# A change to a kernel

A Trainium2 kernel in raw Bass. Each change is traced through the code before it is run; then its result is given, and at the end why.

## The inputs

From the reference program:

~~~python
D_MODEL = 1024
BATCH = 1
SEQ = 1024
DEPTH = 1
DEC_BATCH = 8
DEC_SEQ = 4
PAST_LEN = 2048
PAGE_SIZE = 128
HEAD_DIM = 64
A_HEADS = 8
A_WIDTH = A_HEADS * HEAD_DIM
B_HEADS = 8
B_KV_HEADS = 2
B_GROUP = B_HEADS // B_KV_HEADS
B_WIDTH = B_HEADS * HEAD_DIM
B_KV_WIDTH = B_KV_HEADS * HEAD_DIM
MIX_WIDTH = A_WIDTH + B_WIDTH
DECAY_LORA = 64
ICLR_LORA = 64
GATE_LORA = 128
SHIFT_W = 3 * A_WIDTH + DECAY_LORA + ICLR_LORA + GATE_LORA
IN_W = SHIFT_W + B_WIDTH + 2 * B_KV_WIDTH
WINDOW = 128
ATTN_BLOCK = 128
N_GROUPS = 4
EXPERTS_PER_GROUP = 4
N_EXPERTS = N_GROUPS * EXPERTS_PER_GROUP
TOP_K_INNER = 2
EXPERT_FF = 512
MOE_BLOCK = 128
RMS_EPS = 1e-6
LNX_EPS = 64e-5
DECAY_OFFSET = 0.5
kernel_name = "hymba_rwkv7_swa_sink_hiermoe_step"
~~~

The reference program's inputs, by name, type and shape:

~~~text
x_prompt: float32 [1, 1024, 1024]
x_sample: float32 [8, 4, 1024]
state_rwkv: float32 [1, 8, 8, 64, 64]
state_shift: float32 [1, 8, 1792]
cache_win_k: float32 [1, 8, 128, 2, 64]
cache_win_v: float32 [1, 8, 128, 2, 64]
norm_mix_g: float32 [1, 1024]
w_in: float32 [1, 1024, 2560]
mu_shift: float32 [1, 1792]
w_decay0: float32 [1, 512]
w_decay_up: float32 [1, 64, 512]
w_iclr0: float32 [1, 512]
w_iclr_up: float32 [1, 64, 512]
w_gate_up: float32 [1, 128, 512]
k_k: float32 [1, 512]
k_a: float32 [1, 512]
r_k: float32 [1, 8, 64]
lnx_g: float32 [1, 512]
lnx_b: float32 [1, 512]
attn_sink: float32 [1, 8]
attn_norm_g: float32 [1, 512]
w_out: float32 [1, 1024, 1024]
norm_ffn_g: float32 [1, 1024]
w_route_group: float32 [1, 1024, 4]
b_route_group: float32 [1, 4]
w_route_expert: float32 [1, 1024, 16]
b_route_expert: float32 [1, 16]
w_exp_gate: float32 [1, 16, 1024, 512]
w_exp_up: float32 [1, 16, 1024, 512]
w_exp_down: float32 [1, 16, 512, 1024]
norm_final_g: float32 [1024]
~~~

## The kernel

This version passes the check below. Parts that the changes do not touch are left out, as marked.

~~~python
import numpy as np
import concourse.bass as bass
from concourse import mybir
from contextlib import ExitStack
F32 = mybir.dt.float32
I32 = mybir.dt.int32
U8 = mybir.dt.uint8
ALU = mybir.AluOpType
ACT = mybir.ActivationFunctionType
AX = mybir.AxisListType
P = 128
D = 1024
KB = D // P
# ... lines 14 to 17 left out
HD = 64
# ... lines 19 to 31 left out
W = 1 + SEQ + DB * (DT + 1)
# ... lines 33 to 41 left out
LV = 6
CH = 64
NC = SEQ // CH
NB_ = 2
JB = NT // NB_
# ... lines 47 to 58 left out
rt_ps rt_act rt_dve r_eye rl_ps rl_ok rc_ps rc_ok rg_ps rg_ok ru_ps ru_ok rx_ps rx_ok rxt_ps rxt_ok rm_ps rm_ok
rra_ps re_ok rs_ps rs_ok ryl_ps ryl_ok rsc_ps rsb_ok ryy_ps ry_ok sf_ps sf_ok
# ... lines 61 to 66 left out
def constants():
# ... lines 68 to 71 left out
    r, k = i % CH, np.arange(CH)
    m64 = np.concatenate([r[:, None] < k[None, :], r[:, None] <= k[None, :]], axis=1) * 1.0
    eye64 = np.tile(np.eye(HD), (2, 1))
# ... lines 75 to 78 left out
    table = np.concatenate([ident, head_ones, head_ones / HD, strict, m64, eye64, ones, iota, tokid, tokid < TOK, -(TOK + i[:, None]), -4 * (TOK + P + i[:, None] % 32), i[:, None] // 32], axis=1)
    levels = []
    for lv in range(LV):
        m = 1 << lv
        low = (k[:, None] // (2 * m) == k[None, :] // (2 * m)) & (k[:, None] % (2 * m) >= m) & (k[None, :] % (2 * m) < m)
        levels += [np.tile(low, (2, 1)), np.tile(low.T, (2, 1))]
# ... lines 85 to 98 left out
    same = (i[:, None] % 32 == i[None, :] % 32) * 1.0
# ... lines 100 to 103 left out
TABLE = ["ident", "head_ones", "head_mean", "strict", "m64", "eye64", "ones", "iota", "tokid", "valid", "spareA", "spareB", "quarter"]
TABLE_W = dict(ident=P, head_ones=P, head_mean=P, strict=P, m64=P, eye64=HD, ones=P, iota=CAP, tokid=NT + 1, valid=NT + 1, spareA=1, spareB=1, quarter=1)
VECS = ["norm_mix_g", "mu_shift", "w_decay0", "w_iclr0", "k_k", "k_a", "r_k", "lnx_g", "lnx_b", "attn_norm_g"]
VEC_ROWS = [8, 14, 4, 4, 4, 4, 4, 4, 4, 4]
def program(nc, i, o):
    ctx = ExitStack()
    with ctx:
# ... lines 111 to 115 left out
        at, T = 0, {}
        for n in TABLE:
            T[n] = table[:, at:at + TABLE_W[n]]
            at += TABLE_W[n]
        ident = T["ident"]
        level = sb("level", [P, 2 * LV * CH], U8)
        vecs = sb("vecs", [P, sum(VEC_ROWS)])
        at, V = 0, {}
# ... lines 124 to 135 left out
        def part(at, n):
            assert at + n <= ARENA, (at, n)
            return arena[:, at:at + n]
# ... lines 139 to 143 left out
        WR0 = HT0 + KB * W
        T0 = WR0 + 3 * D
        KN0 = T0 + 5 * W1
        SH0 = KN0 + 9 * W1
        wr = part(WR0, 3 * D).rearrange("p (s b c) -> p s b c", s=3, b=KB)
# ... lines 149 to 152 left out
        levelf = part(KN0 + P, 2 * LV * CH)
# ... lines 154 to 188 left out
        C0 = HT0 + 3 * W1
        D_ = {}
        for n, a in (("Vt", C0), ("Bt", C0 + 1024), ("ZG", C0 + 2048), ("TT", C0 + 4096), ("LB", WR0), ("LK", WR0 + 2048), ("M", WR0 + 4096)):
            D_[n] = part(a, 2048 if n in ("ZG", "LB", "LK", "M") else 1024)
        assert C0 + 5120 <= WR0
        Kt = pT[:, LORA, 0:1024].rearrange("p (b j c) -> p b j c", b=NB_, j=JB)
        Vt, Bt = (D_[n].rearrange("p (b j c) -> p b j c", b=NB_, j=JB) for n in ("Vt", "Bt"))
        ZG, M, LB, LK = (D_[n].rearrange("p (b u j c) -> p b u j c", b=NB_, u=2, j=JB) for n in ("ZG", "M", "LB", "LK"))
        TT = D_["TT"].rearrange("p (b h t) -> p b h t", b=NB_, h=2 * JB)
        TLU = D_["M"].rearrange("p (b a h t) -> p b a h t", b=NB_, a=2, h=2 * JB)
        TL, U = TLU[:, :, 0], TLU[:, :, 1]
        so1 = sb("so1", [HD, P])
        Sout = [part(C0 + 5120, P)[0:HD], so1[:, :], D_["TT"][0:HD, 0:P], D_["TT"][0:HD, P:2 * P]]
        shout2 = part(SH0 + DT * 6 * HD, 2 * P)[0:1 + DB, :]
        sst = part(WR0 + 6144, 2048).rearrange("p (v k) -> p v k", v=HD // 2)
        assert WR0 + 8192 <= KN0
# ... lines 205 to 219 left out
        wo8 = part(WR0 + 6144, 8 * D).rearrange("p (b n) -> p b n", b=8)
# ... lines 221 to 227 left out
        sqj2 = part(WR0 + D, D)
        sqj3 = part(F0 + 8192 + D, D)
        h2T = part(VM0 + 2 * D, 2 * D).rearrange("p (s b t) -> p s b t", s=2, b=KB)
        gffn = part(WR0, D)
# ... lines 232 to 299 left out
        same = T["strict"]
# ... lines 301 to 303 left out
        ps = ctx.enter_context(nc.psum_tensor("ps", [P, 8, 512], F32))
# ... lines 305 to 322 left out
        def row(h):
            return slice(h % 2 * HD, (h % 2 + 1) * HD)
        def chunk(c):
            return slice(c * CH, (c + 1) * CH)
        def nth(hp, b, lv, levels):
            return NB_ * levels * hp + NB_ * (lv - 1) + b + 1
        def z_of(hp):
            return pT[:, K_(hp), 1:1 + SEQ]
# ... lines 331 to 336 left out
        def by_chunk(ap, b):
            return ap[:, b * JB * P:(b + 1) * JB * P].rearrange("p (j e t) -> p e j t", j=JB, e=2)
# ... lines 339 to 343 left out
        def _(sp):
# ... lines 345 to 395 left out
            for gp in range(GRP // 2):
                sp.dma_start(sinkb[:, 4 * gp:4 * gp + 4].rearrange("p (v n) -> p v n", v=BKV), i["attn_sink"].rearrange("o (v g n) -> o g v n", v=BKV, n=2)[:, gp].to_broadcast([P, BKV, 2])).then_inc(s["bias_in"], 16)
            for kv in range(BKV):
                sp.dma_start(sinks[:, kv:kv + 1], sink[kv * GRP:(kv + 1) * GRP][:, None, None].to_broadcast([GRP, NS, 1])).then_inc(s["bias_in"], 16)
# ... lines 400 to 462 left out
            sp.wait_ge(s["ryl_ok"], NB_ * HP)
            sp.dma_start(gffn, i["norm_ffn_g"].to_broadcast([P, D])).then_inc(s["g_in"], 16)
            sp.dma_start(wr20[:, :, 0:NG], i["w_route_group"][0].rearrange("(b p) n -> p b n", p=P)).then_inc(s["g_in"], 16)
            sp.dma_start(wr20[:, :, NG:NG + NE], i["w_route_expert"][0].rearrange("(b p) n -> p b n", p=P)).then_inc(s["g_in"], 16)
            sp.dma_start(rbias[:, 0:NG], i["b_route_group"].to_broadcast([P, NG])).then_inc(s["g_in"], 16)
            sp.dma_start(rbias[:, NG:NG + NE], i["b_route_expert"].to_broadcast([P, NE])).then_inc(s["g_in"], 16)
# ... lines 469 to 479 left out
            sp.dma_start(gfin, i["norm_final_g"][None, :].to_broadcast([P, D])).then_inc(s["shift_in"], 16)
# ... lines 481 to 501 left out
            def one_round(r, later):
# ... lines 503 to 507 left out
                for e in range(2, NE):
# ... lines 509 to 519 left out
                    if e == 2:
                        sp.dma_start(same, i["c_same"]).then_inc(s["x0"], 16)
                        for j in range(TQ):
                            sp.dma_start(gq[j * XB:(j + 1) * XB, :], i["norm_final_g"][None, j * TD:(j + 1) * TD].to_broadcast([XB, TD])).then_inc(s["x0"], 16)
# ... lines 524 to 551 left out
        def _(pe):
# ... lines 553 to 605 left out
            def kk_norm(hp):
                pe.wait_ge(s["kk_sq"], hp + 1)
                pe.wait_ge(s["gates_ok"], 2 * hp + 2)
                for g, (a, m) in enumerate(G3B):
                    last = pe.matmul(ps[:, 2 + g, 0:m], T["head_ones"], tD[:, a:a + m], start=True, stop=True)
                last.then_inc(s["kk_ps"], 1)
            def bonus(hp):
                pe.wait_ge(s["bonus_in"], hp + 1)
                for g, (a, m) in enumerate(G3B):
                    last = pe.matmul(ps[:, 5 + g, 0:m], T["head_ones"], tB[:, a:a + m], start=True, stop=True)
# ... lines 616 to 663 left out
            def a_out(u):
# ... lines 665 to 668 left out
                first = 0 if t else 1
                for k in range(first, 2):
                    for kv in range(BKV):
                        last = pe.matmul(ps[kv * HD:(kv + 1) * HD, 6, 2 * gp * P:2 * (gp + 1) * P], vtok[:, t - 1 + k, kv * HD:(kv + 1) * HD],
                                         pt[:, gp, 2 * kv:2 * kv + 2, k, :], start=(k == first), stop=(k == 1))
# ... lines 674 to 748 left out
            QUAD = ((0, 0), (1, 1), (0, 1), (1, 0))
            SQUARE = ((0, 0), (1, 0), (0, 1), (1, 1))
            SWAP = ((0, 0), (0, 1), (1, 1), (1, 0))
            def r_turn(hp, b):
# ... lines 753 to 761 left out
                for n, src in enumerate((v_of(hp), z_of(hp), KBT[hp], NBT[hp])):
# ... lines 763 to 765 left out
            def r_left(hp, b):
                m = 2 * hp + b
                for n, L in enumerate((NBT, KBT)):
                    pe.wait_ge(s["rt_act"], 2 * m + n + 1)
                    pe.wait_ge(s["rt_dve"], 2 * m + n + 1)
                    for j in range(JB):
                        for e, u in QUAD:
                            ct = chunk(2 * (JB * b + j) + e)
                            last = pe.matmul(ps[row(e), 4 * b + 2 * n + u, j * P:(j + 1) * P], L[hp][row(u), ct], zr_of(hp)[row(u), :, ct],
                                             start=True, stop=True)
                    last.then_inc(s["rl_ps"], 1)
            def r_cross(hp, b):
                m = 2 * hp + b
                pe.wait_ge(s["rl_ok"], 4 * m + 2)
                for j in range(JB):
                    for e, u in QUAD:
                        ct = chunk(2 * (JB * b + j) + e)
                        last = pe.matmul(ps[row(e), 4 * b + u, j * CH:(j + 1) * CH], z_of(hp)[row(u), ct], NBT[hp][row(u), ct], start=True, stop=True)
                last.then_inc(s["rc_ps"], 1)
            def r_gain(hp, b):
                m = 2 * hp + b
                pe.wait_ge(s["rl_ok"], 4 * m + 4)
                for j in range(JB):
                    for e, u in SQUARE:
                        last = pe.matmul(ps[row(e ^ u), 4 * b + 2 + u, j * CH:(j + 1) * CH], LK[row(e), b, u, j, 0:CH], Vt[row(e), b, j, row(u)],
                                         start=True, stop=True)
                last.then_inc(s["rg_ps"], 1)
            def r_u(hp, b, lv):
                m = 2 * hp + b
                if lv == 1:
                    pe.wait_ge(s["rc_ok"], m + 1)
                else:
                    pe.wait_ge(s["rx_ok"], nth(hp, b, lv - 1, LV - 2))
                for j in range(JB):
                    for e, u in SQUARE:
                        last = pe.matmul(ps[row(e ^ u), 4 * b + u, j * CH:(j + 1) * CH], LB[row(e), b, u, j, 0:CH], TL[row(e), b, JB * u + j, :],
                                         start=True, stop=True)
                last.then_inc(s["ru_ps"], 1)
            def r_x(hp, b, lv):
                pe.wait_ge(s["ru_ok"], nth(hp, b, lv, LV - 1))
                if lv > 1:
                    pe.wait_ge(s["rxt_ok"], nth(hp, b, lv - 1, LV - 1))
                for j in range(JB):
                    for e, u in SWAP:
                        r, h = row(e ^ u), JB * u + j
                        last = pe.matmul(ps[row(e), 4 * b + u, (JB + j) * CH:(JB + j + 1) * CH], TT[r, b, h, :], U[r, b, h, :], start=True, stop=True)
                last.then_inc(s["rx_ps"], 1)
            def r_xt(hp, b, lv):
                m = 2 * hp + b
                if lv == 1:
                    pe.wait_ge(s["rg_ok"], m + 1)
                if lv == LV - 1:
                    pe.wait_ge(s["ru_ok"], nth(hp, b, lv, LV - 1))
                    pe.wait_ge(s["rxt_ok"], nth(hp, b, lv - 1, LV - 1))
                for h in range(2 * JB):
                    for e in range(2):
                        last = pe.matmul(ps[row(e), 4 * b + 2, h * CH:(h + 1) * CH], U[row(e), b, h, :], TT[row(e), b, h, :], start=True, stop=True)
                last.then_inc(s["rxt_ps"], 1)
            def r_m(hp, b):
                m = 2 * hp + b
                pe.wait_ge(s["rg_ok"], m + 1)
                pe.wait_ge(s["rxt_ok"], nth(hp, b, LV - 1, LV - 1))
                for j in range(JB):
                    for e, u in SWAP:
                        r = row(e ^ u)
                        last = pe.matmul(ps[row(e), 4 * b + u, j * P:(j + 1) * P], TT[r, b, JB * u + j, :], ZG[r, b, u, j, :], start=True, stop=True)
                last.then_inc(s["rm_ps"], 1)
            def r_ra(hp, b):
                m = 2 * hp + b
                pe.wait_ge(s["rm_ok"], 2 * m + 2)
                if hp:
                    pe.wait_ge(s["ry_ok"], hp)
                else:
                    pe.wait_ge(s["f_mx"], 1)
                for j in range(JB):
                    for e, u in QUAD:
                        pe.matmul(ps[row(u), 4 * b + 2 + e, j * CH:(j + 1) * CH], M[row(e), b, u, j, 0:HD], LB[row(e), b, u, j, CH:],
                                  start=True, stop=True)
                    for e, u in QUAD:
                        last = pe.matmul(ps[row(u), 4 * b + 2 + e, (JB + j) * CH:(JB + j + 1) * CH], M[row(e), b, u, j, 0:HD], Bt[row(e), b, j, row(u)],
                                         start=True, stop=True)
                last.then_inc(s["rra_ps"], 1)
            def r_s(hp, b):
                for j in range(JB):
                    for e, u in QUAD:
                        pe.matmul(ps[row(u), 4 * b + e, j * CH:(j + 1) * CH], Kt[row(e), b, j, row(u)], Vt[row(e), b, j, row(u)],
                                  start=True, stop=False, skip_group_check=True)
                    for e, u in QUAD:
                        last = pe.matmul(ps[row(u), 4 * b + e, j * CH:(j + 1) * CH], Bt[row(e), b, j, row(u)], M[row(e), b, u, j, HD:],
                                         start=False, stop=True, skip_group_check=True)
                last.then_inc(s["rs_ps"], 1)
            def r_local(hp, b):
                m = 2 * hp + b
                pe.wait_ge(s["re_ok"], 2 * m + 2)
                for j in range(JB):
                    for e, u in QUAD:
                        pe.matmul(ps[row(u), 4 * b + 2 + e, j * CH:(j + 1) * CH], Vt[row(e), b, j, row(u)], LK[row(e), b, u, j, CH:],
                                  start=True, stop=False, skip_group_check=True)
                    for e, u in QUAD:
                        last = pe.matmul(ps[row(u), 4 * b + 2 + e, j * CH:(j + 1) * CH], M[row(e), b, u, j, HD:], LB[row(e), b, u, j, CH:],
                                         start=False, stop=True, skip_group_check=True)
                last.then_inc(s["ryl_ps"], 1)
            def r_step(hp, c):
                if c == 1:
                    pe.wait_ge(s["rs_ok"], 2 * hp + 2)
                    pe.wait_ge(s["re_ok"], 4 * hp + 4)
                    if hp + 1 < HP:
                        pe.wait_ge(s["rg_ok"], 2 * hp + 4)
                    else:
                        pe.wait_ge(s["ryl_ok"], 2 * HP)
                else:
                    pe.wait_ge(s["rsb_ok"], (NC - 1) * hp + c - 1)
                for u in range(2):
                    last = pe.matmul(ps[row(u), 7, 0:HD], z_of(hp)[row(u), chunk(c)], NBT[hp][row(u), chunk(c - 1)], start=True, stop=True)
                last.then_inc(s["rsc_ps"], 1)
            def r_read(hp):
                pe.wait_ge(s["rsb_ok"], (NC - 1) * (hp + 1))
                if hp == 0:
                    pe.wait_ge(s["ptail_ok"], HP + 1)
                else:
                    pe.wait_ge(s["f_mx"], 2 + 2 * hp)
                for c in range(1, NC):
                    for u in range(2):
                        last = pe.matmul(ps[row(u), 3 + c % 2 * 4, c // 2 * CH:(c // 2 + 1) * CH], NBT[hp][row(u), chunk(c - 1)], r_of(hp)[row(u), chunk(c)],
                                         start=True, stop=True)
                last.then_inc(s["ryy_ps"], 1)
            def b_sums(n):
                pe.wait_ge(s["f_sq"], n + 1)
                if n == 0:
                    pe.wait_ge(s["rg_ok"], 1)
                elif n == 2:
                    pe.wait_ge(s["f_mx"], 1)
                    pe.wait_ge(s["rg_ok"], 3)
                for g in range(2):
                    last = pe.matmul(ps[:, 3, :], T["ones"], osq[:, g, :], start=(n % 2 == 0 and g == 0), stop=(n % 2 == 1 and g == 1))
# ... lines 901 to 907 left out
            def sf_turn(h, bank):
                pe.wait_ge(s["rsb_ok"], (NC - 1) * (h + 1))
                if h < HP - 2:
                    pe.wait_ge(s["rg_ok"], 2 * (h + 2) + 1)
                pe.transpose(ps[0:HD, bank, 0:P], NBT[h][:, chunk(NC - 1)], ident).then_inc(s["sf_ps"], 1)
            def g_mean(h, p, bank):
# ... lines 914 to 918 left out
                pe.matmul(ps[:, bank, :], T["head_mean"], YT[h][:, piece(p)], start=True, stop=True).then_inc(s["f_mean"], 1)
            def g_var(h, p, bank):
                pe.wait_ge(s["f_sq"], 4 + 2 * h + p + 1)
                if h < HP - 2:
                    pe.wait_ge(s["f_yc"], 2 * h + 2) if p == 0 else pe.wait_ge(s["f_mx"], 2 + 2 * h + 1)
                pe.matmul(ps[:, bank, :], T["head_mean"], gsq[:, piece(p)], start=True, stop=True).then_inc(s["f_var"], 1)
            def g_gate(h, p, bank):
                pe.wait_ge(s["lora_act"], 2)
                if h < HP - 1:
                    pe.wait_ge(s["f_sc"], 2 * h + p + 1)
                else:
                    pe.wait_ge(s["f_yc"], 2 * h + 2) if p == 0 else pe.wait_ge(s["f_sc"], 2 * h + 1)
                pe.matmul(ps[:, bank, :], wgate[:, h * P:(h + 1) * P], sgd[:, piece(p)], start=True, stop=True).then_inc(s["f_gate"], 1)
            def y_turn():
                pe.wait_ge(s["sy_in"], 16 * DB)
                for hp in range(HP):
                    last = pe.transpose(ps[:, 6, hp * NS:(hp + 1) * NS], yrow[:, hp * P:(hp + 1) * P], ident[0:NS, 0:NS])
                last.then_inc(s["fs_pe"], 1)
            def y_mean():
                pe.wait_ge(s["fs_act"], 1)
                pe.matmul(ps[:, 6, 0:P], T["head_mean"], yS.rearrange("p h t -> p (h t)"), start=True, stop=True).then_inc(s["fs_pe"], 1)
            def y_var():
                pe.wait_ge(s["fs_act"], 2)
                pe.matmul(ps[:, 6, 0:P], T["head_mean"], gsqS, start=True, stop=True)
                for g in range(GRP):
                    pe.matmul(ps[:, 6, P:P + NS], T["ones"], osqS[:, g * NS:(g + 1) * NS], start=(g == 0), stop=(g == GRP - 1))
                for hp in range(HP):
                    a = P + NS + hp * NS
                    last = pe.matmul(ps[:, 6, a:a + NS], wgate[:, hp * P:(hp + 1) * P], sgd[:, SEQ:W1].rearrange("p (b t) -> p b t", t=DT + 1)[:, :, 1:],
                                     start=True, stop=True)
                last.then_inc(s["fs_pe"], 1)
            pe.wait_ge(s["p_ok"], 60)
            pe.wait_ge(s["smp_ok"], 2 * HP)
            pe.wait_ge(s["ptail_ok"], HP)
            for hp in range(HP):
                for f in (r_turn, r_left, r_cross, r_gain):
                    for b in range(NB_):
                        f(hp, b)
                for lv in range(1, LV):
                    c = 3 * (lv - 1) + 1
                    h = hp - 2
                    r_u(hp, 0, lv)
                    if hp >= 2 and lv == 1:
                        sf_turn(h, 3)
                    if hp:
                        r_step(hp - 1, c)
                    r_u(hp, 1, lv)
                    if hp == 0 and lv in (2, 3):
                        b_sums(lv - 2)
                    elif hp == 1 and lv in (1, 2):
                        b_sums(lv + 1)
                    elif hp == 1 and lv == 5:
                        tail_turn()
                    elif hp >= 2:
                        if lv == 1:
                            g_mean(h, 0, 3)
                        elif lv in (2, 4):
                            g_var(h, lv // 2 - 1, 3)
                        else:
                            g_gate(h, lv // 2 - 1, 3)
                    if lv < LV - 1:
                        r_x(hp, 0, lv)
                    if hp:
                        r_step(hp - 1, c + 1)
                    r_xt(hp, 0, lv)
                    if lv < LV - 1:
                        r_x(hp, 1, lv)
                    if hp:
                        r_step(hp - 1, c + 2)
                    r_xt(hp, 1, lv)
                    if hp >= 2 and lv == 1:
                        g_mean(h, 1, 3)
                for b in range(NB_):
                    r_m(hp, b)
                if hp:
                    r_read(hp - 1)
                for f in (r_ra, r_s, r_local):
                    for b in range(NB_):
                        f(hp, b)
            def w_part(t, hf, b):
                n = toks(t)
                return pe.matmul(ps[0:n, 4 * (t % 2) + hf, :], MX[:, b, t * P:t * P + n], wo[b][:, hf * 512:(hf + 1) * 512], start=(b == 0), stop=(b == 7))
            def project(t):
                pe.wait_ge(s["g_x2"], t - 1)
                if t == NT:
                    for b in range(8):
                        for j in range(4):
                            last = pe.matmul(ps[j * NS:(j + 1) * NS, 0, 0:256], MX[:, b, SEQ:TOK], wo[b][:, j * 256:(j + 1) * 256],
                                             start=(b == 0), stop=(b == 7), tile_position=(0, j * NS))
                    last.then_inc(s["g_ps"], 1)
                    return
                for hf in range(2):
                    for b in range(8):
                        last = w_part(t, hf, b)
                last.then_inc(s["g_ps"], 1)
            for c in range(1, NC):
                r_step(HP - 1, c)
                if c == 1:
                    sf_turn(2, 3)
                    pe.wait_ge(s["wo_in"], 16 * 12)
                elif c == 2:
                    y_turn()
                elif c in (3, 4):
                    g_mean(2, c - 3, 6 - c)
                elif c == 5:
                    y_mean()
                elif c in (6, 7):
                    g_var(2, c - 6, 9 - c)
                elif c == 8:
                    y_var()
                elif c in (12, 14):
                    g_gate(2, c // 2 - 6, 9 - c // 2)
                w_part((c - 1) // 8, (c - 1) // 4 % 2, (c - 1) % 4)
            w_part(1, 1, 3)
            r_read(HP - 1)
            def later(b):
# ... lines 1035 to 1072 left out
            pe.matmul(ps[:, 6, 0:1], rt_["OHs"][:, 0:P], T["ones"][:, 0:1], start=True, stop=True).then_inc(s["r_pe"], 1)
            pe.matmul(ps[:, 7, 0:NTT * NE], T["strict"], rt_["OHs"], start=True, stop=False)
            pe.wait_ge(s["r_act"], 3)
            pe.wait_ge(s["shift_in"], 48)
            pe.matmul(ps[:, 7, 0:NTT * NE], tcol.to_broadcast([P, P]), rt_["tot"], start=False, stop=True).then_inc(s["r_pe"], 1)
            pe.matmul(ps[:, 4, 0:NTT * NE], T["ones"], rt_["OHs"], start=True, stop=True).then_inc(s["r_pe"], 1)
            def turn(g, a, first):
                pe.wait_ge(s[f"xg{a}"], 16 * g + (32 - 16 * a))
                for j in range(2):
                    if not first:
# ... lines 1083 to 1086 left out
                if not first:
# ... lines 1088 to 1092 left out
            def gate_up(g, a, first, early=lambda f: None):
# ... lines 1094 to 1096 left out
                for f in range(4):
                    early(f)
                    if not (first and f < 2):
# ... lines 1100 to 1105 left out
            def down(g, a, first):
                pe.wait_ge(s["ac_ok"], 4 * g + 4)
                for n in range(2):
                    down_half(g, a, n, first)
                down_tail(a)
            def down_half(g, a, n, first, mid=lambda: None):
                if not first:
# ... lines 1113 to 1127 left out
            def one_round(r, later):
# ... lines 1129 to 1138 left out
                two = T["eye64"][:, 0:3 * NE]
# ... lines 1140 to 1186 left out
        def _(act):
# ... lines 1188 to 1260 left out
            def a_turned(u):
                t, kv = u // BKV, u % BKV
                first = 0 if t else 1
# ... lines 1264 to 1266 left out
                act.copy(pt[:, kv, :, first:, :], ps[:, 4:6, :].rearrange("p b (h k q) -> p (b h) k q", h=2, k=2)[:, :, first:, :]).then_inc(s["pt_ok"], 1)
# ... lines 1268 to 1377 left out
            for hp in range(HP):
# ... lines 1379 to 1381 left out
                for b in range(NB_):
# ... lines 1383 to 1391 left out
                    act.copy(TL[:, b], T["eye64"][:, None, :].to_broadcast([P, 2 * JB, CH])).then_inc(s["r_eye"], 1)
                    act.copy(TT[:, b], T["eye64"][:, None, :].to_broadcast([P, 2 * JB, CH])).then_inc(s["r_eye"], 1)
                for b in range(NB_):
                    m = 2 * hp + b
                    act.wait_ge(s["rg_ps"], m + 1)
                    act.copy(ZG[:, b, :, :, HD:], ps[:, 4 * b + 2:4 * b + 4, 0:JB * CH].rearrange("p u (j c) -> p u j c", j=JB)).then_inc(s["rg_ok"], 1)
# ... lines 1398 to 1400 left out
                for lv in range(1, LV):
                    for b in range(NB_):
                        act.wait_ge(s["ru_ps"], nth(hp, b, lv, LV - 1))
                        act.copy(U[:, b].rearrange("p (u j) t -> p u (j t)", u=2), ps[:, 4 * b:4 * b + 2, 0:JB * CH]).then_inc(s["ru_ok"], 1)
# ... lines 1405 to 1424 left out
                for b in range(NB_):
                    m = 2 * hp + b
                    act.wait_ge(s["rm_ps"], m + 1)
                    for u in range(2):
                        act.copy(M[:, b, u].rearrange("p j c -> p (j c)"), ps[:, 4 * b + u, :]).then_inc(s["rm_ok"], 1)
                for b in range(NB_):
                    m = 2 * hp + b
                    act.wait_ge(s["ryl_ps"], m + 1)
                    act.copy(by_chunk(YT[hp], b), ps[:, 4 * b + 2:4 * b + 4, 0:JB * CH].rearrange("p e (j t) -> p e j t", j=JB)).then_inc(s["ryl_ok"], 1)
# ... lines 1434 to 1451 left out
            def mean_square(t):
                n = toks(t)
                act.wait_ge(s["g_x2"], t + 1)
                if t == 0:
                    act.wait_ge(s["ryl_ok"], NB_ * HP)
# ... lines 1457 to 1490 left out
            def silu(g, a, first, between=lambda f: None):
                for f in range(4):
                    act.wait_ge(s["gu_ps"], 4 * g + (f + 1))
                    if not (first and f < 2):
# ... lines 1495 to 1578 left out
        def _(dve):
# ... lines 1580 to 1597 left out
            def x_turned(t):
# ... lines 1599 to 1601 left out
                for j in range(2):
# ... lines 1603 to 1606 left out
                    if t < NT:
                        dve.tensor_tensor(dst, src, g[:, :, None].to_broadcast([P, 4, n]), ALU.mult).then_inc(s["hT_ok"], 1)
# ... lines 1609 to 1620 left out
            def prepare(hp):
# ... lines 1622 to 1630 left out
                for c in range(NT):
                    last = dve.tensor_tensor_scan(tE[:, c * P:(c + 1) * P], T["ones"], tA[:, c * P:(c + 1) * P], 0.0, ALU.mult, ALU.add)
                link(last)
                c3 = tE[:, 0:SEQ].rearrange("p (c t) -> p c t", t=CH)
                link(dve.tensor_copy(gam[:, 0, hp, :], c3[:, :, CH // 2 - 1]))
                link(dve.tensor_tensor(c3, c3, gam[:, 0, hp, :][:, :, None].to_broadcast([P, NC, CH]), ALU.subtract))
                dve.tensor_copy(gam[:, 1, hp, :], c3[:, :, CH - 1])
# ... lines 1638 to 1687 left out
            def a_norm(u):
# ... lines 1689 to 1694 left out
                dve.tensor_tensor(pn[:, :, a:], sc[:, b, :, a:], ast[:, 56 + 4 * b:60 + 4 * b][:, :, None].to_broadcast([P, GRP, 2 * P - a]), ALU.mult).then_inc(s["p_norm"], 1)
# ... lines 1696 to 1702 left out
            def s_norm():
# ... lines 1704 to 1706 left out
                dve.tensor_tensor(ssc, ssc, ast[:, 44:46][:, :, None].to_broadcast([P, 2, 160]), ALU.mult).then_inc(s["sa_dve"], 1)
# ... lines 1708 to 1719 left out
                elif k == 12:
                    s_norm()
            for hp in range(HP):
                prepare(hp)
            half = gamma[:, :, 0:NT]
            link(dve.tensor_tensor(half, gam[:, 0, :, 0:NC:2], gam[:, 1, :, 0:NC:2], ALU.add))
            link(dve.tensor_tensor(gam[:, 0, :, 1:NC:2], gam[:, 0, :, 1:NC:2], half, ALU.subtract))
            dve.tensor_tensor(gam[:, 1, :, 0:NC - 1], gam[:, 1, :, 0:NC - 1], gam[:, 0, :, 1:NC], ALU.add).then_inc(s["gam_ok"], 1)
            def lm(lv, tr, n):
                k = 2 * lv + tr
                return level[:, k * CH:(k + 1) * CH][:, None, :].to_broadcast([P, n, CH])
            m64 = T["m64"][:, None, :].to_broadcast([P, JB, P])
            def r_turned(hp, b):
                m = 2 * hp + b
                dve.wait_ge(s["rt_ps"], 4 * m + 2)
                zt = ps[:, 4 * b + 1, :].rearrange("p (j u c) -> p j u c", j=JB, u=2)
                dve.tensor_copy(ZG[:, b, 0, :, 0:HD], zt[:, :, 0])
                dve.tensor_copy(ZG[row(1), b, 1, :, 0:HD], zt[row(0), :, 1])
                dve.tensor_copy(ZG[row(0), b, 1, :, 0:HD], zt[row(1), :, 1]).then_inc(s["rt_dve"], 1)
                dve.wait_ge(s["rt_ps"], 4 * m + 4)
                dve.tensor_copy(Bt[:, b].rearrange("p j c -> p (j c)"), ps[:, 4 * b + 3, :]).then_inc(s["rt_dve"], 1)
            def r_masked(hp, b):
                m = 2 * hp + b
                dve.wait_ge(s["r_eye"], 2 * m + 2)
                dve.wait_ge(s["rl_ps"], 2 * m + 1)
                for u in range(2):
                    src = ps[:, 4 * b + u, :].rearrange("p (j c) -> p j c", j=JB)
                    dve.tensor_tensor(LB[:, b, u], src, m64, ALU.mult)
                    tt = TT[:, b, JB * u:JB * (u + 1), :]
                    if u:
                        dve.copy_predicated(tt[row(1)], lm(0, 1, JB)[row(0)], src[row(0), :, 0:CH])
                        dve.copy_predicated(tt[row(0)], lm(0, 1, JB)[row(1)], src[row(1), :, 0:CH]).then_inc(s["rl_ok"], 1)
                    else:
                        dve.copy_predicated(tt, lm(0, 1, JB), src[:, :, 0:CH]).then_inc(s["rl_ok"], 1)
                dve.wait_ge(s["rl_ps"], 2 * m + 2)
                for u in range(2):
                    dve.tensor_tensor(LK[:, b, u], ps[:, 4 * b + 2 + u, :].rearrange("p (j c) -> p j c", j=JB), m64, ALU.mult).then_inc(s["rl_ok"], 1)
            def r_crossed(hp, b):
                dve.wait_ge(s["rc_ps"], 2 * hp + b + 1)
                for u in range(2):
                    last = dve.copy_predicated(TL[:, b, JB * u:JB * (u + 1), :], lm(0, 0, JB), ps[:, 4 * b + u, 0:JB * CH].rearrange("p (j c) -> p j c", j=JB))
                last.then_inc(s["rc_ok"], 1)
            def r_x_in(hp, b, lv):
                dve.wait_ge(s["rx_ps"], nth(hp, b, lv, LV - 2))
                dve.copy_predicated(TL[:, b].rearrange("p (u j) t -> p u j t", u=2), lm(lv, 0, 2 * JB).rearrange("p (u j) t -> p u j t", u=2),
                                    ps[:, 4 * b:4 * b + 2, JB * CH:].rearrange("p u (j t) -> p u j t", t=CH)).then_inc(s["rx_ok"], 1)
            def r_xt_in(hp, b, lv):
                dve.wait_ge(s["rxt_ps"], nth(hp, b, lv, LV - 1))
                dve.copy_predicated(TT[:, b], lm(lv, 1, 2 * JB), ps[:, 4 * b + 2, :].rearrange("p (h t) -> p h t", t=CH)).then_inc(s["rxt_ok"], 1)
            def r_stepped(hp, c):
                dve.wait_ge(s["rsc_ps"], (NC - 1) * hp + c)
                st = NBT[hp][:, chunk(c)]
                dve.scalar_tensor_tensor(st, ps[:, 7, 0:HD], gamma[:, hp, c:c + 1], st, ALU.mult, ALU.add).then_inc(s["rsb_ok"], 1)
            def r_reads(hp):
                dve.wait_ge(s["ryl_ok"], 2 * hp + 2)
                dve.wait_ge(s["ryy_ps"], hp + 1)
                y = YT[hp].rearrange("p (j e t) -> p e j t", j=NT, e=2)
                for e in range(2):
                    src = ps[:, 3 + 4 * e, :].rearrange("p (j t) -> p j t", j=NT)
                    last = dve.tensor_tensor(y[:, e, 1 - e:], y[:, e, 1 - e:], src[:, 1 - e:], ALU.add)
                last.then_inc(s["ry_ok"], 1)
            def r_outer(hp, b):
                m = 2 * hp + b
                dve.wait_ge(s["rra_ps"], m + 1)
                src = ps[:, 4 * b + 2:4 * b + 4, :].rearrange("p e (a j t) -> p a e j t", a=2, j=JB)
                r = by_chunk(r_of(hp), b)
                dve.tensor_tensor(r, src[:, 0], r, ALU.add).then_inc(s["re_ok"], 1)
                dve.tensor_tensor(by_chunk(z_of(hp), b), src[:, 1], T["eye64"][:, None, None, :].to_broadcast([P, 2, JB, HD]), ALU.add).then_inc(s["re_ok"], 1)
            def r_states(hp, b):
                m = 2 * hp + b
                dve.wait_ge(s["rs_ps"], m + 1)
                g = gamma[:, hp, b * 2 * JB:(b + 1) * 2 * JB].rearrange("p (j e) -> p e j", e=2)
                dve.tensor_tensor(by_chunk(NBT[hp], b), ps[:, 4 * b:4 * b + 2, 0:JB * CH].rearrange("p e (j t) -> p e j t", j=JB),
                                  g[:, :, :, None].to_broadcast([P, 2, JB, HD]), ALU.mult).then_inc(s["rs_ok"], 1)
            def b_scale(p, half):
                dve.wait_ge(s["f_std"], p + 1)
                for g in (2 * half, 2 * half + 1):
                    x = MX[:, g, piece(p)]
                    last = dve.scalar_tensor_tensor(x, x, V["attn_norm_g"][:, g:g + 1], ps[:, 3, :], ALU.mult, ALU.mult)
                if half:
                    last.then_inc(s["f_mx"], 1)
            def g_center(h, p, bank):
                n = 2 * h + p
                y = YT[h][:, piece(p)]
                dve.wait_ge(s["f_mean"], n + 1)
                dve.tensor_tensor(y, y, ps[:, bank, :], ALU.subtract).then_inc(s["f_yc"], 1)
            def g_scale(h, p, bank):
                n = 2 * h + p
                dve.wait_ge(s["f_yc"], n + 1)
                dve.wait_ge(s["f_std"], 2 + n + 1)
                link(dve.scalar_tensor_tensor(ps[:, bank, :], YT[h][:, piece(p)], V["lnx_g"][:, h:h + 1], ps[:, bank, :], ALU.mult, ALU.mult))
                dve.scalar_tensor_tensor(MX[:, 4 + h, piece(p)], BV[h][:, piece(p)], V["lnx_b"][:, h:h + 1], ps[:, bank, :], ALU.add, ALU.add).then_inc(s["f_sc"], 1)
            def g_final(h, p, bank):
                n = 2 * h + p
                dst = MX[:, 4 + h, piece(p)]
                dve.wait_ge(s["f_sc"], n + 1)
                dve.wait_ge(s["f_gate"], n + 1)
                dve.tensor_tensor(dst, dst, ps[:, bank, :], ALU.mult).then_inc(s["f_mx"], 1)
            yall = yS.rearrange("p h t -> p (h t)")
            def y_center():
                dve.wait_ge(s["fs_pe"], 2)
                dve.tensor_tensor(yall, yall, ps[:, 6, 0:P], ALU.subtract).then_inc(s["fs_dve"], 1)
            def y_out(hp):
                dve.wait_ge(s["fs_act"], 4)
                y = yS[:, hp, :]
                link(dve.tensor_tensor(y, y, grsS[:, hp * NS:(hp + 1) * NS], ALU.mult))
                link(dve.tensor_scalar(y, y, V["lnx_g"][:, hp:hp + 1], V["lnx_b"][:, hp:hp + 1], ALU.mult, ALU.add))
                link(dve.tensor_tensor(by4(y), by4(y), sample4(BV[hp][:, SEQ:W1] if hp else bv0s), ALU.add))
            def y_final():
                for g in range(GRP):
                    dve.scalar_tensor_tensor(MX[:, g, SEQ:TOK], qs[:, g * NS:(g + 1) * NS], V["attn_norm_g"][:, g:g + 1], grsS[:, P:P + NS], ALU.mult, ALU.mult)
                dve.tensor_tensor(MX[:, 4:8, SEQ:TOK], yS[:, :, :], ps[:, 6, P + NS:2 * P + NS].rearrange("p (h t) -> p h t", h=HP), ALU.mult).then_inc(s["fs_dve"], 1)
            dve.wait_ge(s["level_ok"], 1)
            dve.wait_ge(s["gamma_ok"], 1)
            for hp in range(HP):
                for f in (r_turned, r_masked, r_crossed):
                    for b in range(NB_):
                        f(hp, b)
                if hp == 0:
                    dve.wait_ge(s["prev_ok"], 14)
                    dve.wait_ge(s["rt_ps"], 4 * NB_)
                    mix(GD, pT[:, V_(0), 0:W1]).then_inc(s["mixed"], 1)
                    dve.tensor_copy(bv0s, BV[0][:, SEQ:W1])
                h = hp - 2
                for lv in range(1, LV):
                    c = 3 * (lv - 1) + 1
                    if hp:
                        r_stepped(hp - 1, c)
                    if hp == 0 and lv >= 4:
                        b_scale(0, lv - 4)
                    elif hp == 1 and lv in (3, 4):
                        b_scale(1, lv - 3)
                    elif hp >= 2:
                        if lv == 2:
                            g_center(h, 1, 3)
                        elif lv in (3, 5):
                            g_scale(h, lv // 2 - 1, 3)
                    if lv < LV - 1:
                        r_x_in(hp, 0, lv)
                    if hp:
                        r_stepped(hp - 1, c + 1)
                    if hp >= 2:
                        if lv == 1:
                            g_center(h, 0, 3)
                        elif lv in (3, 5):
                            g_final(h, lv // 2 - 1, 3)
                    r_xt_in(hp, 0, lv)
                    if lv < LV - 1:
                        r_x_in(hp, 1, lv)
                    if hp:
                        r_stepped(hp - 1, c + 2)
                    r_xt_in(hp, 1, lv)
                if hp:
                    r_reads(hp - 1)
                for f in (r_outer, r_states):
                    for b in range(NB_):
                        f(hp, b)
            for c in range(1, NC):
                r_stepped(HP - 1, c)
                if c in (4, 5):
                    g_center(2, c - 4, 7 - c)
                elif c == 6:
                    y_center()
                elif c in (10, 11):
                    g_scale(2, c - 10, 13 - c)
                elif c in (12, 14):
                    g_final(2, c // 2 - 6, 9 - c // 2)
                if c >= 12:
                    y_out(c - 12)
            r_reads(HP - 1)
            g_center(3, 0, 2)
            g_center(3, 1, 3)
            y_final()
            g_scale(3, 0, 7)
            g_scale(3, 1, 2)
            g_final(3, 0, 3)
            g_final(3, 1, 7)
            for t in range(NTT):
                n = toks(t)
                dve.wait_ge(s["x2_in"], 16 if t < 3 else 32 if t == 3 else 64)
                dve.wait_ge(s["g_ps"], t + 1 if t < NT else NTT + 1)
                add = ps[0:n, 4 * (t % 2):4 * (t % 2) + 2, :].rearrange("p b c -> p (b c)") if t < NT else sqj2[0:n, :]
                dve.tensor_tensor(X2[0:n, t, :], X2[0:n, t, :], add, ALU.add)\
                   .then_inc(s["g_x2"], 1)
                dve.wait_ge(s["g_x2"], t + 1)
                dve.wait_ge(s["std_ok"], NTT + t + 1)
                if t == 0:
                    dve.wait_ge(s["g_in"], 16 * 5)
                if t >= 2:
                    dve.wait_ge(s["hT_ps"], 2 * NTT + 2 * (t - 1))
                    dve.wait_ge(s[f"h2o{t % 2}"], 32 * (t // 2))
                link(dve.reciprocal(stat[0:n, 20 + t:21 + t], stat[0:n, 10 + t:11 + t]))
                dve.scalar_tensor_tensor(h2[0:n, t % 2, :], X2[0:n, t, :], stat[0:n, 20 + t:21 + t], gffn[0:n, :], ALU.mult, ALU.mult).then_inc(s["h_ok"], 1)
            X = rt_
            by = lambda n, k: X[n].rearrange("p (t k) -> p t k", k=k)
            wide = lambda ap, k: ap[:, :, None].to_broadcast([P, NTT, k])
            lg = by("lg", 20)
            first4 = T["iota"][:, 0:4][:, None, :].to_broadcast([P, NTT, 4])
            def first_max(src, top, out, tmp):
# ... lines 1919 to 1926 left out
            link(dve.tensor_tensor(lg[:, 0:NT, :], ps[:, 3, 0:NT * 20].rearrange("p (t k) -> p t k", k=20), rbias[:, None, :].to_broadcast([P, NT, 20]), ALU.add))
# ... lines 1928 to 1934 left out
            link(dve.tensor_tensor(pr, le, by("ohg", 4)[:, :, :, None].to_broadcast([P, NTT, NG, EPG]), ALU.mult))
# ... lines 1936 to 1938 left out
            link(dve.tensor_tensor(by("ohg", 4), by("ohg", 4), wide(T["valid"], 4), ALU.mult))
# ... lines 1940 to 1945 left out
            for name, oh in (("OH1", oh1), ("OH2", oh2)):
                O = X[name].rearrange("p (t g j) -> p t g j", t=NTT, g=NG)
                link(dve.tensor_tensor(O, by("ohg", 4)[:, :, :, None].to_broadcast([P, NTT, NG, EPG]),
                                       oh[:, :, None, :].to_broadcast([P, NTT, NG, EPG]), ALU.mult))
# ... lines 1950 to 1955 left out
            for k, name in enumerate(("OH1", "OH2")):
                ks = slice(k * NTT, (k + 1) * NTT)
                dve.tensor_tensor(OHX[:, ks, 0], by(name, NE), wide(T["tokid"], NE), ALU.mult)
# ... lines 1959 to 1982 left out
            def one_round(r, later):
# ... lines 1984 to 1988 left out
                for a, b in HOTS:
                    n = b - a
                    dve.tensor_tensor(hot[:, a:b, :], T["iota"][:, None, :].to_broadcast([P, n, CAP]), X["rk"][:, a:b][:, :, None].to_broadcast([P, n, CAP]),
# ... lines 1992 to 2000 left out
                again(dve.tensor_scalar(X["t16"], ps[:, 7, NE:2 * NE], -1.0, T["spareA"], ALU.add, ALU.mult))
# ... lines 2002 to 2007 left out
                again(dve.tensor_scalar(X["u16"], ps[:, 6, NE:2 * NE], -1.0, T["spareB"], ALU.add, ALU.mult))
                again(dve.scalar_tensor_tensor(X["u16"], ps[:, 6, 0:NE], float(TQ), X["u16"], ALU.mult, ALU.add))
                again(dve.tensor_scalar(X["u16"], X["u16"], T["quarter"], None, ALU.add))
# ... lines 2011 to 2106 left out
        def _(pool):
# ... lines 2108 to 2111 left out
            for hp in range(HP):
# ... lines 2113 to 2116 left out
                pool.tensor_tensor(z_of(hp), tD[:, 0:SEQ], tA[:, 0:SEQ], ALU.mult).then_inc(s["scaled"], 1)
# ... lines 2118 to 2132 left out
            for t in range(DT):
                row = lambda a: svv[:, t, a, :][:, None, :].to_broadcast([P, HD // 2, HD])
                link(pool.tensor_tensor(stm, sst, row(0), ALU.mult))
                pool.tensor_tensor(sst, sst, row(3), ALU.mult)
                sum_keys(ssa[:, :, None])
                link(pool.tensor_tensor(stm, row(1), ssa[:, :, None].to_broadcast([P, HD // 2, HD]), ALU.mult))
                link(pool.tensor_tensor(sst, sst, stm, ALU.add))
                for vh in range(2):
                    q = slice(vh * HD, (vh + 1) * HD)
                    v = svv[q, t, 5, vh * (HD // 2):(vh + 1) * (HD // 2)]
                    last = pool.tensor_tensor(stm[q], svv[q, t, 2, :][:, None, :].to_broadcast([HD, HD // 2, HD]), v[:, :, None].to_broadcast([HD, HD // 2, HD]), ALU.mult)
                link(last)
                link(pool.tensor_tensor(sst, sst, stm, ALU.add))
                link(pool.tensor_tensor(stm, sst, row(4), ALU.mult))
# ... lines 2147 to 2239 left out
~~~

## The check

Each version is built for the chip and then run in the instruction-level simulator with its race detector on. The run must end, and the outputs must be finite and agree with the reference within bounds. A version can fail by a data race, a semaphore race, a deadlock, NaN or inf, wrong values, a read of memory that it has not written, or a refusal by the build. The simulator fills memory that was never written with NaN and refuses most reads of bytes that still belong to an earlier tile. The race detector takes semaphore waits and drains, with what follows from them, as order. Queue order serves between TensorE's matmuls and transposes, except in the row-tile case below; on another engine it does not order a compute instruction's write after an earlier compute instruction's read, whatever the distance. It also counts as data races, when nothing orders them, two engines on one PSUM bank and 32-partition quadrant, reads included; two matmuls from different row tiles of one tiling mode into one bank and quadrant; and two Pool instructions in which different Q7 cores both read or both write the same 16 partitions, the cores being counted from each operand's start partition. A wait on an engine's compute instruction covers its earlier compute instructions. Most reads of SBUF or PSUM bytes last written under another tensor's name are refused, padding included.

## Change 1, to the kernel above

~~~diff
--- before.py
+++ after.py
@@ -810,13 +810,19 @@
                         r, h = row(e ^ u), JB * u + j
                         last = pe.matmul(ps[row(e), 4 * b + u, (JB + j) * CH:(JB + j + 1) * CH], TT[r, b, h, :], U[r, b, h, :], start=True, stop=True)
                 last.then_inc(s["rx_ps"], 1)
-            def r_xt(hp, b, lv):
-                m = 2 * hp + b
+            def r_flip(hp, b, lv):
+                pe.wait_ge(s["rx_ok"], nth(hp, b, lv, LV - 2))
                 if lv == 1:
-                    pe.wait_ge(s["rg_ok"], m + 1)
-                if lv == LV - 1:
-                    pe.wait_ge(s["ru_ok"], nth(hp, b, lv, LV - 1))
-                    pe.wait_ge(s["rxt_ok"], nth(hp, b, lv - 1, LV - 1))
+                    pe.wait_ge(s["rg_ok"], 2 * hp + b + 1)
+                for j in range(JB):
+                    for e, u in SQUARE:
+                        h = JB * u + j
+                        last = pe.matmul(ps[row(e ^ u), 4 * b + 2, h * CH:(h + 1) * CH], TL[row(e), b, h, :], T["eye64"][row(e)], start=True, stop=True)
+                last.then_inc(s["rxt_ps"], 1)
+            def r_xt(hp, b):
+                lv = LV - 1
+                pe.wait_ge(s["ru_ok"], nth(hp, b, lv, LV - 1))
+                pe.wait_ge(s["rxt_ok"], nth(hp, b, lv - 1, LV - 1))
                 for h in range(2 * JB):
                     for e in range(2):
                         last = pe.matmul(ps[row(e), 4 * b + 2, h * CH:(h + 1) * CH], U[row(e), b, h, :], TT[row(e), b, h, :], start=True, stop=True)
@@ -962,7 +968,11 @@
                         sf_turn(h, 3)
                     if hp:
                         r_step(hp - 1, c)
+                    if lv > 1:
+                        r_flip(hp, 0, lv - 1)
                     r_u(hp, 1, lv)
+                    if lv > 1:
+                        r_flip(hp, 1, lv - 1)
                     if hp == 0 and lv in (2, 3):
                         b_sums(lv - 2)
                     elif hp == 1 and lv in (1, 2):
@@ -980,12 +990,14 @@
                         r_x(hp, 0, lv)
                     if hp:
                         r_step(hp - 1, c + 1)
-                    r_xt(hp, 0, lv)
                     if lv < LV - 1:
                         r_x(hp, 1, lv)
+                    else:
+                        r_xt(hp, 0)
                     if hp:
                         r_step(hp - 1, c + 2)
-                    r_xt(hp, 1, lv)
+                    if lv == LV - 1:
+                        r_xt(hp, 1)
                     if hp >= 2 and lv == 1:
                         g_mean(h, 1, 3)
                 for b in range(NB_):
@@ -1763,7 +1775,11 @@
                 dve.wait_ge(s["rx_ps"], nth(hp, b, lv, LV - 2))
                 dve.copy_predicated(TL[:, b].rearrange("p (u j) t -> p u j t", u=2), lm(lv, 0, 2 * JB).rearrange("p (u j) t -> p u j t", u=2),
                                     ps[:, 4 * b:4 * b + 2, JB * CH:].rearrange("p u (j t) -> p u j t", t=CH)).then_inc(s["rx_ok"], 1)
-            def r_xt_in(hp, b, lv):
+            def r_flipped(hp, b, lv):
+                dve.wait_ge(s["rxt_ps"], nth(hp, b, lv, LV - 1))
+                dve.tensor_copy(TT[:, b].rearrange("p h t -> p (h t)"), ps[:, 4 * b + 2, :]).then_inc(s["rxt_ok"], 1)
+            def r_xt_in(hp, b):
+                lv = LV - 1
                 dve.wait_ge(s["rxt_ps"], nth(hp, b, lv, LV - 1))
                 dve.copy_predicated(TT[:, b], lm(lv, 1, 2 * JB), ps[:, 4 * b + 2, :].rearrange("p (h t) -> p h t", t=CH)).then_inc(s["rxt_ok"], 1)
             def r_stepped(hp, c):
@@ -1845,6 +1861,9 @@
                     c = 3 * (lv - 1) + 1
                     if hp:
                         r_stepped(hp - 1, c)
+                    if lv > 1:
+                        for b in range(NB_):
+                            r_flipped(hp, b, lv - 1)
                     if hp == 0 and lv >= 4:
                         b_scale(0, lv - 4)
                     elif hp == 1 and lv in (3, 4):
@@ -1863,12 +1882,14 @@
                             g_center(h, 0, 3)
                         elif lv in (3, 5):
                             g_final(h, lv // 2 - 1, 3)
-                    r_xt_in(hp, 0, lv)
                     if lv < LV - 1:
                         r_x_in(hp, 1, lv)
+                    else:
+                        r_xt_in(hp, 0)
                     if hp:
                         r_stepped(hp - 1, c + 2)
-                    r_xt_in(hp, 1, lv)
+                    if lv == LV - 1:
+                        r_xt_in(hp, 1)
                 if hp:
                     r_reads(hp - 1)
                 for f in (r_outer, r_states):
~~~

### Trace

**Step 1. The hunks in order.**
- PE `r_xt(hp, b, lv)` becomes two functions. `r_flip(hp, b, lv)` writes bank `4 * b + 2` from `TL` and `eye64`, waits on `rx_ok` (and on `rg_ok` at level 1), and increments `rxt_ps`. `r_xt(hp, b)` remains for level 5 only.
- PE loop: for lv > 1, flip(0, lv-1) goes before `r_u(hp, 1, lv)` and flip(1, lv-1) after it.
- PE loop tail: `r_xt` runs only at lv 5. `r_x(hp, 1, lv)` runs directly after the second step.
- DVE: the new `r_flipped` copies all of bank `4 * b + 2` into `TT[:, b]` and increments `rxt_ok`. `r_xt_in` is fixed at level 5.
- DVE loop: `r_flipped` for both b after the first `r_stepped` when lv > 1.
- DVE loop tail: `r_xt_in` runs at lv 5 only.

**Step 2. Counts of `rxt_ps` and `rxt_ok`.** With LV = 6 and NB_ = 2, nth(hp, b, lv, 5) = 10hp + 2(lv-1) + b + 1. For hp = 0, PE issues flip(0,1), flip(1,1) during lv 2, giving 1 and 2. During lv 3 it gives 3 and 4, and during lv 5 it gives 7 and 8. Then `r_xt` gives 9 and 10. The DVE waits are 1, 2, ..., 8 in `r_flipped` and 9, 10 in `r_xt_in`. For hp = 1 the numbers start at 11. `r_m` waits for nth(hp, b, 5, 5), which is 10hp + 9 + b, and that is reached. The counts agree.

**Step 3. Can the queues block each other?** For `rx_ok`, nth(hp, b, lv, 4) = 8hp + 2(lv-1) + b + 1. At lv 2, flip(0,1) needs 8hp + 1 and flip(1,1) needs 8hp + 2. Both come from the DVE's `r_x_in` in iteration lv 1, which need `rx_ps` from PE's lv 1. DVE at lv 2 runs `r_stepped(c)` first, and PE issued `r_step(c)` before the flips. DVE then waits for both flips. PE between them has only `r_u(hp, 1, 2)`, which needs `rx_ok` 8hp + 2, already given. `r_x(hp, 0, 2)` follows and needs `rxt_ok` from `r_flipped`. At lv 5, `r_xt(hp, 0)` needs `ru_ok` from ACT and `rxt_ok` 10hp + 7, from DVE's flip of level 4. No cycle appears in the printed lines.

**Step 4. Is the transpose placed where its readers want it?** `r_u` reads `TL[row(e), b, JB * u + j, :]` and writes its product at `row(e ^ u)`, so `U` for (e, u) lies on `row(e ^ u)`. `r_x` reads `TT[r, b, h, :]` and `U[r, b, h, :]` with r = `row(e ^ u)`. The flip takes `TL[row(e), b, h, :]`, multiplies its transpose by the 64x64 identity, and writes `row(e ^ u)` at columns h*64. For (e, u) = (1, 1), j = 0: h = 4, source partitions 64-127, output partitions 0-63, columns 256-319. That is where `TT` for (1, 1) is expected. `eye64` is tiled twice over the partitions, so `T["eye64"][row(e)]` is an identity on either half. Eight pieces of 64 columns fill 512 fp32, one bank. The values are right by this arithmetic.

**Step 5. Do the overwrites of `TL` and `TT` have order?** `r_flipped(hp, b, 1)` overwrites `TT`, which `r_x(hp, b, 1)` read. It waits for `rxt_ps`, from a flip later than that `r_x` on PE, so the read is covered. `r_x_in` at level 2 changes `TL` after `rx_ps`, whose matmuls follow the flip of level 1 on PE. A next flip into bank `4 * b + 2` follows `r_x(hp, b, lv)`, which waited for `rxt_ok` of level lv-1, so DVE has finished its read. Level 1's flip waits for `rg_ok` at m + 1, so ACT has evacuated `r_gain`.

**Step 6. How do the flips sit on the array?** JB = 4 and the order is `SQUARE = ((0, 0), (1, 0), (0, 1), (1, 1))`. The operands start at partition 0 or 64, so each matmul is a 64-row tile set by `row(e)`, with a 64-column tile set by `row(e ^ u)`. For b = 0, j = 0 the writes all go to bank 2:
- (0,0): row tile 0, output partitions 0-63, columns 0-63.
- (1,0): row tile 64, output partitions 64-127, columns 0-63.
- (0,1): row tile 0, output partitions 64-127, columns 256-319.
- (1,1): row tile 64, output partitions 0-63, columns 256-319.

Does one quadrant of bank 2 receive two row tiles? The second and third matmuls both write quadrants 2 and 3, from row tile 64 and row tile 0. The first and fourth both write quadrants 0 and 1, from row tiles 0 and 64. The columns differ, but the Trainium skill's PSUM page says that the collision goes by bank and quadrant, and that two TensorE writes from different row tiles of one tiling mode there raise the error.

**Step 7. Does anything separate them?** Inside `r_flip` the waits stand before the loop, and the only increment is on the last matmul. The second and third matmuls are adjacent with no wait or drain. The check names this pair as a data race and excludes row tiles from queue order. Does another use of `SQUARE` have the same shape? `r_u` puts u in the bank, `4 * b + u`: within bank 4b, e = 0 writes row 0 and e = 1 writes row 1, and within bank 4b + 1 these swap. Each bank and quadrant there sees one row tile. `r_gain` likewise uses `4 * b + 2 + u`. The old `r_xt` had one bank but kept input and output both at `row(e)`. The flip alone combines one bank with crossed halves.

**Step 8. Remaining places.** `r_xt(hp, b)` keeps input and output on `row(e)`, so its own matmuls are separate. Its start follows `rxt_ok` of level 4, which covers the last flip. The DVE copy reads fp32 PSUM into SBUF, one PSUM input, which is legal. `r_m`, `r_step` and the bank 3 work keep their waits and banks.

**Step 9. Forecast.** Counts, placement and buffer order close. The fault is the one in steps 6 and 7: in the first `r_flip(0, 0, 1)`, row tiles 0 and 64 write bank 2 in the same quadrants with nothing between. It is present on every schedule and in every flip, so the race detector should report a data race in PSUM before any output is compared.

Verdict before the run: it fails with a data race (chance of passing: 3 in 100).

### Result

The version failed with a data race.

~~~text
PsumBankConflict: PSUM bank conflict (core 0): PE WRITE(ps) and the earlier PE WRITE(ps) both use PSUM bank 2, partitions 64-95, and nothing orders them: the earlier instruction is PE instruction #1200 and engine PE is only synchronized with PE instructions through #1166. PSUM collision: two Tensor Engine matmuls from different row tiles (stationary operands at SBUF partitions 64 and 0, tiling mode 64x64) write the same PSUM bank quadrant (partitions 64-127 and 64-127) without ordering. The PE array runs different row tiles of one tiling mode concurrently; on trn2 this is NRT error 1004 (PSUM_COLLISION) at 4 or more fp32 columns per matmul and silently wrong sums at 1-2 columns.
Prior Instruction I-2079 :  PE Matmult out=[dt.float32@ps_set+263168:[[4096, 64], [1, 64]]] in=[dt.float32@table_set+65472:[[1013, 64], [1, 64]], dt.float32@arena_set+3207036:[[49580, 64], [1, 64]]] start_tensor_calc=True stop_tensor_calc=True tile_size=(64, 64) tile_position=(64, 64) 
Current Instruction I-2080 :  PE Matmult out=[dt.float32@ps_set+263424:[[4096, 64], [1, 64]]] in=[dt.float32@table_set+640:[[1013, 64], [1, 64]], dt.float32@arena_set+34172:[[49580, 64], [1, 64]]] start_tensor_calc=True stop_tensor_calc=True tile_size=(64, 64) tile_position=(0, 64) 
~~~

## Trying a fix

Steps 6 and 7 found this fault. I-2079 is (e, u) = (1, 0), tile (64, 64); I-2080 is (0, 1), tile (0, 64). Both write bank 2, partitions 64-127, columns 0-63 and 256-319. One row tile must serve all flips: 128-row `TL` against an `ident` half selects e and keeps the single bank.

~~~diff
--- before.py
+++ after.py
@@ -818,5 +818,5 @@
                     for e, u in SQUARE:
                         h = JB * u + j
-                        last = pe.matmul(ps[row(e ^ u), 4 * b + 2, h * CH:(h + 1) * CH], TL[row(e), b, h, :], T["eye64"][row(e)], start=True, stop=True)
+                        last = pe.matmul(ps[row(e ^ u), 4 * b + 2, h * CH:(h + 1) * CH], TL[:, b, h, :], ident[:, row(e)], start=True, stop=True)
                 last.then_inc(s["rxt_ps"], 1)
             def r_xt(hp, b):
~~~

Every flip now contracts all 128 partitions, so its matmuls share row tile 0 and queue order serves in bank `4 * b + 2`. The zero half of `ident` removes the other e, whose `TL` is finite and covered by the `rx_ok` wait. `a_out` already uses a 128-row operand with 64 output partitions at 64. Counts and space stay. The remaining risk is a fault hidden by the first, perhaps around left-out lines; the printed waits show none. Chance of passing: 88 in 100.

The patched version passed the check.

The run confirms that a single row tile per flip removes the conflict, and that outputs, counts and waits pass; it was not run on a chip. The patch cures the fault and keeps `r_flip` whole. It gives up the two 64-row tiles that could run side by side. "One row tile must serve all flips" is too strong: a real wait at every change of u, also from u = 1 of one j to u = 0 of the next, would also order them; with all the u = 0 matmuls issued first, one such wait inside each flip would do.

## Why change 1 failed

The deciding rule is in the stated check and the Trainium skill's PSUM page: writes from different row tiles of one tiling mode into one bank and quadrant must be ordered. Queue order does not serve there. Before the change, the old `r_xt` kept input and output both on `row(e)`, so within its loop each quadrant of the bank saw one row tile.

A chip would be harmed too: the skill page reports error 1004 at four or more fp32 columns per matmul, and these have 64. Not run there.

The trace in hindsight. Steps 6 and 7 decided it: step 6 lists the writes to bank 2, and step 7 finds no wait between them. The first result left the deadlock and value arguments of steps 2 to 5 untested, since the run stopped at the conflict. The patched version ran to the end with the same counts, waits and output placement and passed, which bears those arguments out for this kernel. Step 3 rests on printed lines only. No second fault showed.

To carry over. When a change makes matmuls from different row tiles share one PSUM bank, tabulate row tile, output quadrants and bank for each pair that no wait or drain separates. Two row tiles of one tiling mode that meet in one bank and quadrant need a real order, even at disjoint columns, or a form in which they do not meet: separate banks or quadrants, or one row tile that makes all the writes.
